# A change to a kernel

A Trainium2 kernel in raw Bass. Each change is traced through the code before it is run; then its result is given, and at the end why.

## The inputs

From the reference program:

~~~python
D_MODEL = 1024
BATCH = 1
SEQ = 256
DEPTH = 2
CHUNK = 64
N_META = 16
N_PAD = CHUNK - N_META
N_MIXERS = 2
RMS_EPS = 1e-6
L2_EPS = 1e-6
GDN_QK_HEADS = 8
GDN_V_HEADS = 16
GDN_HEAD_DIM = 128
GDN_CONV = 4
GDN_KEY_DIM = GDN_QK_HEADS * GDN_HEAD_DIM
GDN_VAL_DIM = GDN_V_HEADS * GDN_HEAD_DIM
GDN_QKV_DIM = 2 * GDN_KEY_DIM + GDN_VAL_DIM
GDN_IN = GDN_QKV_DIM + GDN_VAL_DIM + 2 * GDN_V_HEADS
ML_HEADS = 4
ML_QK_DIM = 128
ML_V_DIM = 256
ML_GATE_CAP = 15.0
ML_QK_TOT = ML_HEADS * ML_QK_DIM
ML_V_TOT = ML_HEADS * ML_V_DIM
ML_IN = 2 * ML_QK_TOT + 2 * ML_V_TOT + 2 * ML_HEADS
FFN_DIM = 2816
FFN_CONV = 3
N_GDN_LAYERS = (DEPTH + 1) // 2
N_ML_LAYERS = DEPTH // 2
DEPTH_2 = 1
MEM_LEN = 256
CHUNK_2 = 128
SG_GROUPS = 8
SG_GROUP_DIM = 64
SG_WIDTH = SG_GROUPS * SG_GROUP_DIM
MLA_HEADS = 8
MLA_NOPE = 64
MLA_ROPE = 32
MLA_V = 64
MLA_QK = MLA_NOPE + MLA_ROPE
MLA_Q_RANK = 384
MLA_KV_RANK = 256
MLA_WIDTH = MLA_HEADS * MLA_V
MEM_HEADS = 4
MEM_HEAD_DIM = 128
N_BRANCH = 3
def setup_inputs(seed=0):
    out = dict(first_inputs(seed))
    for name, value in second_inputs(seed + 1).items():
        if name != "x":
            out[name + "_2"] = value
    return out
def setup_inputs(seed=0):
    import zlib
    import numpy as np
    out = dict(_drawn_inputs(seed))
    spreads = {}
    factors = {'ffn_conv_b': 4.093,
     'ffn1_norm_2': 5.904,
     'mix_norm_2': 5.487,
     'b_gate_2': 8.0,
     'sg_ln_g_2': 22.352,
     'sg_ln_b_2': 47.763,
     'sg_b_2': 3.609,
     'mla_cq_norm_2': 8.0,
     'mla_ckv_norm_2': 8.0,
     'mla_q_norm_2': 8.0,
     'mla_k_norm_2': 8.0,
     'mem_norm_2': 8.0,
     'mem_q_norm_2': 8.0,
     'mem_k_norm_2': 8.0,
     'ffn2_norm_2': 6.057}
    for name, (base, spread) in spreads.items():
        noise = np.random.default_rng([zlib.crc32(name.encode()), seed]).standard_normal(out[name].shape)
        drawn = base * np.exp(spread * noise) if base else spread * noise
        out[name] = __import__('jax').numpy.asarray(drawn.astype(out[name].dtype))
    for name, factor in factors.items():
        out[name] = (out[name] * factor).astype(out[name].dtype)
    return out
~~~

## The kernel

This version passes the check below. Parts that the changes do not touch are left out, as marked.

~~~python
from contextlib import ExitStack
import numpy as np
import concourse.bass as bass
from concourse import mybir
F32 = mybir.dt.float32
F32R = mybir.dt.float32r
I32 = mybir.dt.int32
ALU = mybir.AluOpType
ACT = mybir.ActivationFunctionType
AX_X = mybir.AxisListType.X
P = 128
D = 1024
# ... lines 13 to 134 left out
def program(nc, x_t, meta_t, mem_t, positions, stream, consts, params, sg_w_t, sg_bias, out_t, counts):
    with ExitStack() as ctx:
# ... lines 137 to 141 left out
        S = Steps(make_sem, counts)
# ... lines 143 to 354 left out
        def split_act(act, use, src, hi, blocks, n, ready=None):
# ... lines 356 to 377 left out
        def by_step(pe, use, per=1):
            return lambda k: pe.wait_ge(*S.at("x_lo", k // per, use)) if k % per == 0 else None
        gain = lambda name, base=0: (lambda k: pm(name, base + k))
        def idle_products(pe, n, bank=6, width=T):
            for i in range(n):
                pe.matmul(ps[bank][:, 0:width], ones, cn("causal")[:, 0:width], start=True, stop=True)
# ... lines 384 to 392 left out
        def norm_act(act, use, src, blocks, n, width, ready=None, kind="norm", table=True):
# ... lines 394 to 402 left out
            S.inc(act.activation(rms_of[kind][:, 1, 0:n], stat[kind][:, 0:n], ACT.Sqrt, bias=bias, scale=1.0 / width), f"{kind}_act", "rms")
# ... lines 404 to 429 left out
        def norm_pe(pe, use, blocks, n, kind="norm"):
# ... lines 431 to 435 left out
        def input_sum_pe(pe, use, k, n=SEQ):
# ... lines 437 to 441 left out
        def norm_dve(dve, use, n, src, gain, dst, blocks, add=None, kind="norm", after=None):
# ... lines 443 to 461 left out
        def rown_act(act, use, squares, n, rows, scale, eps, table=True):
# ... lines 463 to 700 left out
            for l in range(1, L0):
                if l == 1:
                    pool.wait_ge(*S.at("first_dve", "XT0"))
                else:
                    pool.wait_ge(*S.at("first_pe", f"Y{l - 1}"))
                inc(pool.tensor_tensor(c0["Am"], c0["A0T"], over(lvl[0:META, l, 0:META], HV), ALU.mult), f"Am{l}")
        def first_diff_dve(dve):
            dve.wait_ge(S.sem("first_rows_in"), 16)
            S.inc(dve.tensor_tensor(c0["dec"], bc0[0:META, 32:48, :], over(cn("causal")[0:META, 0:META], HV), ALU.add), "first_dve")
            S.own(dve, "first_dve")
            S.inc(dve.tensor_tensor(c0["dec"], c0["dec"], down(colv[0:META, 0, 1, :], META), ALU.subtract), "first_dve", "diff")
        def first_decay_dve(dve):
            dve.wait_ge(*S.at("first_act", "dec"))
            S.inc(dve.tensor_tensor(c0["decb"], c0["dec"], bc0[0:META, 16:32, :], ALU.mult), "first_dve", "decb")
        def first_keys_dve(dve):
            dve.wait_ge(S.sem("first_rows_in"), 32)
            for u in (7, 15):
                dve.wait_ge(*S.at("qkv_act", turn=u + CONV_AHEAD))
            S.inc(dve.tensor_tensor(kn0, qkv[:, 8:16, 0:META], bc0[:, 8:16, :], ALU.mult), "first_dve")
            S.inc(dve.tensor_tensor(qn0, qkv[:, 0:8, 0:META], bc0[:, 0:8, :], ALU.mult), "first_dve", "kn")
        def first_dve(dve):
            inc = lambda ins, step=None: S.inc(ins, "first_dve", step)
            own = lambda: S.own(dve, "first_dve")
            own()
            dve.wait_ge(*S.at("first_pe", "kq"))
            kk, kq = (ps[6][0:META, 128 * i:128 * (i + 1)].rearrange("p (a b) -> p a b", b=META) for i in range(2))
            inc(dve.tensor_tensor(by2(c0["A0T"]), two(kk), by2(c0["decb"]), ALU.mult))
            own()
            inc(dve.tensor_tensor(c0["Y"], c0["A0T"], over(lvl[0:META, 0, 0:META], HV), ALU.mult))
            own()
            inc(dve.tensor_tensor(c0["XT"], over(ident[0:META, 0:META], HV), c0["Y"], ALU.subtract), "XT0")
            inc(dve.tensor_tensor(by2(c0["attn"]), two(kq), by2(c0["dec"]), ALU.mult), "attn")
            def values(half):
                dve.wait_ge(*S.at("first_pe", f"vtok{half}"))
                for b in (2 * half, 2 * half + 1):
                    inc(dve.tensor_tensor(vb0[0:META, 4 * b:4 * b + 4, :], tile4(ps[2 + b][0:META, :]),
                                          down(colv[0:META, 0, 0, 4 * b:4 * b + 4], P), ALU.mult), "vb" if b == 3 else None)
            for l in range(1, L0):
                if l < L0 - 1:
                    dve.wait_ge(*S.at("first_pe", f"XX{l}"))
                    inc(dve.tensor_tensor(c0["X"], c0["X"], ps[7][0:META, 256:512].rearrange("p (a b) -> p a b", b=META), ALU.subtract))
                dve.wait_ge(*S.at("first_pe", f"XXT{l}"))
                inc(dve.tensor_tensor(c0["XT"], c0["XT"], ps[6][0:META, 256:512].rearrange("p (a b) -> p a b", b=META), ALU.subtract), f"XT{l}")
                if l == 1:
                    for b in range(2):
                        kt = two(tile4(ps[b][0:META, :]))
                        inc(dve.tensor_tensor(by2(ktl0[0:META, 8 * b:8 * b + 8, :]), kt, by2(down(colv[0:META, 0, 2, 8 * b:8 * b + 8], P)), ALU.mult),
                            "ktl" if b else None)
                    values(0)
                elif l == 2:
                    values(1)
            ahead_kn(dve, 0)
            ahead_diff(dve, 0)
            dve.wait_ge(*S.at("first_pe", "S"))
            for b in range(2):
                inc(dve.tensor_copy(St0[:, 4 * b:4 * b + 4, :], tile4(ps[b])), "S" if b else None)
        def first_decay_act(act):
            act.wait_ge(*S.at("first_dve", "diff"))
            S.inc(act.activation(c0["dec"], c0["dec"], ACT.Exp), "first_act", "dec")
        def first_act(act):
            inc = lambda ins, step=None: S.inc(ins, "first_act", step)
            act.wait_ge(*S.at("first_pe", "X"))
            inc(act.activation(c0["X"], ps[7][0:META, 256:512].rearrange("p (a b) -> p a b", b=META), ACT.Copy), "X")
            for l in range(1, L0):
                act.wait_ge(*S.at("first_pe", f"Y{l}"))
                inc(act.activation(c0["Y"], ps[7][0:META, 0:256].rearrange("p (a b) -> p a b", b=META), ACT.Copy), f"Y{l}")
            act.wait_ge(*S.at("first_pe", "vn"))
            for b in range(4):
                inc(act.activation(vb0[0:META, 4 * b:4 * b + 4, :], tile4(ps[2 + b][0:META, :]), ACT.Copy), "vn" if b == 3 else None)
            ahead_exp(act, 0)
            act.wait_ge(*S.at("first_pe", "S"))
            for b in (2, 3):
                inc(act.activation(St0[:, 4 * b:4 * b + 4, :], tile4(ps[b]), ACT.Copy), "S" if b == 3 else None)
            act.wait_ge(*S.at("first_pe", "o"))
            inc(act.activation(qkv[:, 16:32, 0:META], ps[6][:, 0:256].rearrange("p (a b) -> p a b", b=META), ACT.Copy), "o")
        def first_pe(pe):
            inc = lambda ins, step=None: S.inc(ins, "first_pe", step)
            small = lambda b, half, h: ps[b][0:META, 256 * half + h * META:256 * half + (h + 1) * META]
            pe.wait_ge(*S.at("first_dve", "kn"))
            for h in range(HQ):
# ... lines 781 to 786 stand in the diff
                    mm = pe.transpose(ps[h // 4][0:META, h % 4 * P:(h % 4 + 1) * P], kn0[:, h, :], ident)
                inc(mm, "ktok")
            def values(half):
                for h in range(8 * half, 8 * half + 8):
                    mm = pe.transpose(ps[2 + h // 4][0:META, h % 4 * P:(h % 4 + 1) * P], qkv[:, 16 + h, 0:META], ident)
                inc(mm, f"vtok{half}")
            pe.wait_ge(*S.at("first_dve", "XT0"))
# ... lines 794 to 799 stand in the diff
                    pe.wait_ge(*S.at("first_act", "X"))
                pe.wait_ge(*S.at("first_dve", f"XT{l - 1}"))
# ... lines 802 to 807 stand in the diff
                    values(1)
                pe.wait_ge(*S.at("first_act", f"Y{l}"))
                if l < L0 - 1:
                    for h in range(HV):
                        mm = pe.matmul(small(7, 1, h), c0["XT"][:, h, :], c0["Y"][:, h, :], start=True, stop=True)
                    inc(mm, f"XX{l}")
                if l == 1:
                    pe.wait_ge(*S.at("first_dve", "attn"))
# ... lines 816 to 833 stand in the diff
                           on_all(scratch, t * (4 * T) + 16 * T, (16 * T, 3), (T, 4), (1, T))).then_inc(S.sem("bc_in"), 16)
        def fetch_norm_rows(pool, t):
            pool.dma_start(bc[:, 0:4, :].rearrange("p (a b) t -> p a b t", b=2),
                           on_all(scratch, t * (2 * T), (8 * T, 2), (T, 2), (1, T))).then_inc(S.sem("bc_in"), 16)
        def ahead_kn(dve, t):
            S.begin("ahead_dve")
            dve.wait_ge(S.sem("bc_in"), t * 32 + 32)
            qk = work[:, 0:16 * T].rearrange("p (s g h t) -> p s g h t", s=2, h=2, t=T)
            S.inc(dve.tensor_tensor(qn, qk[:, 0, t, :, :], bc[:, 0:2, :], ALU.mult), "ahead_dve")
            S.inc(dve.tensor_tensor(kn, qk[:, 1, t, :, :], bc[:, 2:4, :], ALU.mult), "ahead_dve", "kn")
        def ahead_diff(dve, t):
            for c in (1, 2):
                t0, n = TILES[c]
                S.inc(dve.tensor_tensor(buf[c]["dec"], bc[:, 8:12, t0:t0 + n], over(cn("causal")[:, 0:P], 4), ALU.add), "ahead_dve")
            for c in (1, 2):
                S.own(dve, "ahead_dve", t)
                g_col = colv[:, c, 1, :].rearrange("p (g h) -> p g h", h=4)[:, t, :]
                S.inc(dve.tensor_tensor(buf[c]["dec"], buf[c]["dec"], down(g_col, P), ALU.subtract), "ahead_dve", f"diff{c}")
        def ahead_v(act, t):
            S.begin("ahead_act")
            v = work[:, 16 * T:32 * T].rearrange("p (g h t) -> p g h t", h=4, t=T)[:, t, :, META:T]
            S.inc(act.activation(vs[:, :, META:T], v, ACT.Copy), "ahead_act", "v")
        def ahead_exp(act, t):
            for c in (1, 2):
                act.wait_ge(*S.at("ahead_dve", f"diff{c}", t))
                S.inc(act.activation(buf[c]["dec"], buf[c]["dec"], ACT.Exp), "ahead_act", f"dec{c}")
        def ahead_beta(pool, t):
            S.begin("ahead_pool")
            for c in (1, 2):
                t0, n = TILES[c]
                pool.wait_ge(*S.at("ahead_act", f"dec{c}", t))
                S.inc(pool.tensor_tensor(buf[c]["decb"], buf[c]["dec"], bc[:, 4:8, t0:t0 + n], ALU.mult), "ahead_pool", f"decb{c}")
        CHUNKS, TOP = (1, 2), L1 - 1
        def group_pool(pool, g, last):
            inc = lambda ins, step=None: S.inc(ins, "scan_pool", step)
            S.begin("scan_pool")
            def on_level(c, l):
                B = buf[c]
                inc(pool.tensor_tensor(B["Am"], B["A0T"], over(lvl[:, l, :], 4), ALU.mult), f"Am{c}.{l}")
            for c in CHUNKS:
                pool.wait_ge(*S.at("scan_dve", f"A0T{c}", g))
                on_level(c, 1)
            inc(pool.tensor_tensor(by2(qd[:, :, META:T]), two(qn[:, :, META:T]), by2(bc[:, 12:16, META:T]), ALU.mult), "qd")
            for l in range(2, L1):
                for c in CHUNKS:
                    pool.wait_ge(*S.at("scan_pe", f"Y{c}.{l - 1}", g))
                    on_level(c, l)
                if l == 3 and not last:
                    pool.wait_ge(*S.at("scan_dve", "decayed", g))
                    pool.wait_ge(*S.at("scan_pool", "qd", g))
                    fetch_gate_rows(pool, g + 1)
                    fetch_norm_rows(pool, g + 1)
            if not last:
                ahead_beta(pool, g + 1)
        def group_dve(dve, g, last):
            inc = lambda ins, step=None: S.inc(ins, "scan_dve", step)
            own = lambda: S.own(dve, "scan_dve", g)
            S.begin("scan_dve")
            cv = colv[:, :, :, :].rearrange("p c q (g h) -> p c q g h", h=4)
            cb = colb[:, :, :].rearrange("p c (g h) -> p c g h", h=4)
            half = lambda v, i: tile4(v)[:, 2 * i:2 * i + 2, :]
            for c in CHUNKS:
                B = buf[c]
                dve.wait_ge(*S.at("scan_pe", f"kk{c}", g))
                dve.wait_ge(*S.at("ahead_pool", f"decb{c}", g))
                inc(dve.tensor_tensor(by2(B["A0T"]), two(half(bank(c, 0), 0)), by2(B["decb"]), ALU.mult), f"A0T{c}")
                own()
                inc(dve.tensor_tensor(B["Y"], B["A0T"], over(lvl[:, 0, :], 4), ALU.mult))
                own()
                inc(dve.tensor_tensor(B["XT"], over(ident, 4), B["Y"], ALU.subtract), f"XT{c}.0")
            def attn(c):
                B = buf[c]
                inc(dve.tensor_tensor(by2(B["attn"]), two(half(bank(c, 3), 0)), by2(B["dec"]), ALU.mult))
            def keys(c, name, scale):
                inc(dve.tensor_tensor(by2(buf[c][name]), two(half(bank(c, 3), 1)), by2(down(scale, P)), ALU.mult), f"{name}{c}")
            for l in range(1, L1):
                for c in CHUNKS:
                    B = buf[c]
                    dve.wait_ge(*S.at("scan_pe", f"XXT{c}.{l}", g))
                    for pair in range(2):
# ... lines 914 to 935 left out
            inc(dve.tensor_tensor(St2, St2, tile4(bank(1, 3)), ALU.add), "S")
# ... lines 937 to 1528 left out
        def input_dve(dve, k, use, gain_of, n=SEQ):
# ... lines 1530 to 1535 left out
        def input_scale_dve(dve, use, n=SEQ):
# ... lines 1537 to 2229 left out
        def _(pe):
# ... lines 2231 to 2235 left out
            def o_block(k):
                if k == 10:
                    idle_products(pe, 5)
# ... lines 2239 to 2259 left out
            for layer in range(2):
# ... lines 2261 to 2267 left out
                idle_products(pe, 9)
# ... lines 2269 to 2272 left out
                idle_products(pe, 9)
# ... lines 2274 to 2279 left out
            idle_products(pe, 7, bank=6)
# ... lines 2281 to 2318 left out
            idle_products(pe, 9)
# ... lines 2320 to 2464 left out
~~~

## The check

Each version is built for the chip and then run in the instruction-level simulator with its race detector on. The run must end, and the outputs must be finite and agree with the reference within bounds. A version can fail by a data race, a semaphore race, a deadlock, NaN or inf, wrong values, a read of memory that it has not written, or a refusal by the build. The simulator fills memory that was never written with NaN and refuses most reads of bytes that still belong to an earlier tile.

## Change 1, to the kernel above

~~~diff
--- before.py
+++ after.py
@@ -781,6 +781,7 @@
                 pe.matmul(small(6, 0, h), kn0[:, h, :], kn0[:, h, :], start=True, stop=True)
                 mm = pe.matmul(small(6, 0, 8 + h), kn0[:, h, :], qn0[:, h, :], start=True, stop=True)
             inc(mm, "kq")
+            idle_products(pe, 5, bank=5)
             def keys():
                 pe.wait_ge(*S.at("qkv_act", turn=31 + CONV_AHEAD))
                 for h in range(HQ):
@@ -794,6 +795,7 @@
             for h in range(HV):
                 mm = pe.transpose(small(7, 1, h), c0["XT"][:, h, :], ident[0:META, 0:META])
             inc(mm, "X")
+            idle_products(pe, 3, bank=5)
             for l in range(1, L0):
                 pe.wait_ge(*S.at("first_pool", f"Am{l}"))
                 if l == 1:
@@ -802,6 +804,7 @@
                 for h in range(HV):
                     mm = pe.matmul(small(7, 0, h), c0["Am"][:, h, :], c0["X"][:, h, :], start=True, stop=True)
                 inc(mm, f"Y{l}")
+                idle_products(pe, 1, bank=5)
                 if l == 1:
                     keys()
                 elif l == 2:
@@ -816,18 +819,26 @@
                 for h in range(HV):
                     mm = pe.matmul(small(6, 1, h), c0["Y"][:, h, :], c0["XT"][:, h, :], start=True, stop=True)
                 inc(mm, f"XXT{l}")
+                idle_products(pe, 1, bank=5)
                 if l == 1:
                     values(0)
             pe.wait_ge(*S.at("first_dve", f"XT{L0 - 1}"))
             for h in range(HV):
                 mm = pe.matmul(ps[2 + h // 4][0:META, h % 4 * P:(h % 4 + 1) * P], c0["XT"][:, h, :], vb0[0:META, h, :], start=True, stop=True)
+                if h % 4 == 3:
+                    idle_products(pe, 1, bank=5, width=P)
             inc(mm, "vn")
+            idle_products(pe, 3, bank=5)
             pe.wait_ge(*S.at("first_act", "vn"))
             for h in range(HV):
                 mm = pe.matmul(ps[h // 4][:, h % 4 * P:(h % 4 + 1) * P], ktl0[0:META, h, :], vb0[0:META, h, :], start=True, stop=True)
+                if h % 4 == 3:
+                    idle_products(pe, 1, bank=5, width=P)
             inc(mm, "S")
             for h in range(HV):
                 mm = pe.matmul(ps[6][:, h * META:(h + 1) * META], vb0[0:META, h, :], c0["attn"][:, h, :], start=True, stop=True)
+                if h % 4 == 3:
+                    idle_products(pe, 1, bank=5, width=P)
             inc(mm, "o")
         def fetch_gate_rows(pool, t):
             pool.dma_start(bc[:, 4:16, :].rearrange("p (a b) t -> p a b t", b=4),
~~~

### Trace

1. The hunks in order:
 - After `inc(mm, "kq")`: five idle products into bank 5, width T.
 - After `inc(mm, "X")`: three into bank 5.
 - After `inc(mm, f"Y{l}")`: one per level into bank 5.
 - After `inc(mm, f"XXT{l}")`: one per level into bank 5. In the `vn` loop, one of width P after h = 3, 7, 11, 15; then three of width T after `inc(mm, "vn")`.
 - In the `S` and `o` loops, one of width P after each fourth head, into bank 5.
 No wait and no increment is added.

2. The helper is `pe.matmul(ps[bank][:, 0:width], ones, cn("causal")[:, 0:width], start=True, stop=True)`. It writes real data into columns 0 to width-1 on the output's partitions. Its operands are those of the existing calls with bank 6. Legality closes there: a matmul into one PSUM bank, with widths T and P. T's definition is left out, but the existing default call uses the same slice.

3. Who owns bank 5 in this phase? `values(half)` transposes into `ps[2 + h // 4]`. Half 0 takes h = 0..7, banks 2 and 3. Half 1 takes h = 8..15, banks 4 and 5, with h = 12 in columns 0:128 of bank 5 and h = 15 in 384:512. The `vn` products use the same map, so h = 12..15 are in bank 5.

4. First hunk: is bank 5 free after `kq`? PE has waited only for `first_dve` "kn", which follows `qkv_act` turn 15 + CONV_AHEAD. `keys()` later waits for turn 31 + CONV_AHEAD before it touches banks 0 and 1. Whether turns 16 to 31 evacuate bank 5 depends on projection lines left out, so this stays open and carries no weight.

5. Hunks two and three, trip l = 1: the idle products after `X` and `Y1` precede any token in bank 5. `values(0)` after `XXT1` writes banks 2 and 3 only. The idle product after `XXT1` touches nothing of this phase that is live. At l = 2 the one after `Y2` comes before `values(1)`, and matmuls start and complete in program order on TensorE, so the transposes land over it. These do no harm within the printed phase.

6. Trip l = 2, second half. PE order is `values(1)` with `vtok1`, wait for act `Y2`, `XX2` if L0 exceeds 3, `XXT2`, then the new product into bank 5. DVE order is wait `XXT2`, subtract into `c0["XT"]`, then `values(1)`: wait `vtok1`, read bank 4 (b = 2), read bank 5 (b = 3) through `tile4(ps[2 + b][0:META, :])`. Could DVE have read bank 5 before PE overwrites it? No: DVE reaches that read only after `XXT2`, which completes immediately before the idle product on PE. No PE wait lies between `XXT2` and the product. The read and the write are unordered, in the same bank and same quadrant, with T or at least the columns of h = 12 overlapping. The Trainium skill's PSUM page says that a TensorE write and a VectorE read of one bank and quadrant at once is a collision, and that such accesses need a semaphore by bank and quadrant. The value would also be wrong: `ones` times the mask replaces tokens.

7. Does a later wait cover it? PE's next DVE wait is `XT2` in trip l = 3, which comes after the added product and is itself incremented before DVE's `values(1)`. The idle product after `Y3` is therefore also not ordered with the bank 5 read. Only `XT3`, awaited before `vn`, follows that read in DVE order, and it is too late. L0 is defined in omitted lines; the `elif l == 2` branch supplying `vb0` heads 8..15 shows that the trip runs.

8. The `vn` loop. The idle products at h = 3, 7 and 11 precede the writes of heads 12..15 and are overwritten. At h = 15, the product overwrites columns 0:P, which is h = 12's result. `inc(mm, "vn")` is attached to the real matmul of h = 15, before that product. ACT waits `vn` and copies banks 2..5 by `tile4(ps[2 + b][0:META, :])`, with b = 3 on bank 5. The idle product and the three of width T have no order with that ACT read, since PE's `pe.wait_ge(*S.at("first_act", "vn"))` comes after them. This is a second race and it corrupts head 12 as well.

9. `S` and `o` loops: PE has waited for `first_act` "vn", so ACT's read of bank 5 is done. These loops write banks 0..3 and 6. Nothing printed in this phase reads bank 5 then; later scan ownership goes through `bank(c, i)`, left out.

10. No wait or increment changed, so no deadlock or semaphore fault arises. The earliest printed fault is the product after `XXT2` against DVE's bank 5 read, followed by the `vn` case against ACT. Both would also spoil values, but the race detector should meet the unordered bank access first. The forecast is a data race on PSUM bank 5.

Verdict before the run: it fails with a data race (chance of passing: 3 in 100).

### Result

The version failed with a data race.

~~~text
PsumBankConflict: PSUM bank conflict (core 0): DVE READ(bank5) and the earlier PE WRITE(bank5) both use PSUM bank 5, partitions 0-31, and nothing orders them: the earlier instruction is PE instruction #970 and engine DVE is only synchronized with PE instructions through #969.
Prior Instruction I-8096 :  PE Matmult out=[dt.float32@bank5_set:[[512, 128], [1, 272]]] in=[dt.float32@consts_sb_set+256:[[2067, 128], [1, 272]], dt.float32@consts_sb_set+128:[[2067, 128], [1, 128]]] start_tensor_calc=True stop_tensor_calc=True tile_size=(128, 128) tile_position=(0, 0) 
Current Instruction I-4369 : DVE TensorTensor out=[dt.float32@work_set+18944:[[23552, 16], [1, 512]]] in=[dt.float32@bank5_set:[[512, 16], [1, 512]], dt.float32@colv_set+12:[[144, 16], [1, 4], [0, 128]]] op=AluOpType.mult  update:S[first_dve]++1
~~~

## Trying a fix

Step 6 found this fault. PE #970, 272 columns wide, is the idle product after `XXT2`; DVE, synchronized through #969, is reading bank 5 for `vb0` (b = 3) in `values(1)`. Y3, XXT3 and `vn` products need mending too; XT2 frees bank 0.

~~~diff
--- before.py
+++ after.py
@@ -805,5 +805,5 @@
                     mm = pe.matmul(small(7, 0, h), c0["Am"][:, h, :], c0["X"][:, h, :], start=True, stop=True)
                 inc(mm, f"Y{l}")
-                idle_products(pe, 1, bank=5)
+                idle_products(pe, 2 if l == 2 else 1, bank=5 if l < 3 else 0)
                 if l == 1:
                     keys()
@@ -820,5 +820,6 @@
                     mm = pe.matmul(small(6, 1, h), c0["Y"][:, h, :], c0["XT"][:, h, :], start=True, stop=True)
                 inc(mm, f"XXT{l}")
-                idle_products(pe, 1, bank=5)
+                if l != 2:
+                    idle_products(pe, 1, bank=5 if l < 3 else 0)
                 if l == 1:
                     values(0)
@@ -827,7 +828,7 @@
                 mm = pe.matmul(ps[2 + h // 4][0:META, h % 4 * P:(h % 4 + 1) * P], c0["XT"][:, h, :], vb0[0:META, h, :], start=True, stop=True)
                 if h % 4 == 3:
-                    idle_products(pe, 1, bank=5, width=P)
+                    idle_products(pe, 1, bank=0, width=P)
             inc(mm, "vn")
-            idle_products(pe, 3, bank=5)
+            idle_products(pe, 3, bank=0)
             pe.wait_ge(*S.at("first_act", "vn"))
             for h in range(HV):
~~~

The XXT2 product moves ahead of `values(1)`, so the number of products stays the same. From trip 3 until `S`, bank 0 is idle: its `ktl` read precedes the awaited XT2, and the S products overwrite it. S and o products keep bank 5, which ACT has released by `vn`. The remaining risk is a left-out reader of bank 0 or a later owner of bank 5, which looks small. Chance of passing: 88 in 100.

The patched version passed the check.

The passing run, not repeated on a chip, confirms the three hunks together, none alone. The patch cures the fault: every product into bank 5 is now ordered against the printed reads of it. No product is lost, but the slot right after `XXT2` goes empty. Taking the last trip as l = 3 and bank 0 as otherwise unread guesses at left-out lines. Of the `vn` products, those at h = 3, 7 and 11 were already safe.

## Why change 1 failed

The deciding rule, from the message and the Trainium skill's PSUM page, is that two engines' accesses to one bank and quadrant need a semaphore order. Before the change, PE's next write to bank 5 after its `values(1)` was in the `vn` loop, behind the wait for `XT{L0 - 1}`.

A chip would be harmed: the page gives a collision error and wrong read data for simultaneous access, and a product that lands before the read replaces tokens. The chip case is not run.

The trace in hindsight. The forecast was right, and step 6 decided it, naming the product and the b = 3 read. Its answer "No" to whether DVE could have read first is too strong: the read could come before or after the product, since nothing orders them, as the same step then says. It left the overlap loose; the 272 columns cover heads 12 and 13 and 16 columns of head 14. Step 7 took L0 as 4, whose definition is left out, and it passed over the product after `XXT3`, which is unordered against the same read. Step 8 names only head 12 as corrupted, but the three products of width T after `vn` also reach head 13 and part of head 14. Step 4 was left open on unprinted lines; the patched version keeps those five products in bank 5, which settles it for the simulator only. The same holds for the `S` and `o` products of step 9. The second fault of step 8, against ACT's `vn` copy, was not reached by the failing run and is absent from the patched version, as is the `Y3` case of step 7.

To carry over. When dummy matmuls are added, check for each one which accesses other engines make to its bank and quadrant, and whether semaphores order each access before or after the dummy. Check also that the dummy does not overwrite data that is still to be read.
